# A change to a kernel

A Trainium2 kernel in Tile. Each change is traced through the code before it is run; then its result is given, and at the end why.

## The inputs

From the reference program:

~~~python
D_MODEL = 1024
BATCH = 1
SEQ = 256
DEPTH = 2
N_EVEN = (DEPTH + 1) // 2
N_ODD = DEPTH // 2
EPS = 1e-6
ROPE_THETA = 10000.0
D_FF = -(-(8 * D_MODEL) // (3 * 256)) * 256
CONV_WIDTH = D_MODEL // 2
POOL_WIDTH = D_MODEL - CONV_WIDTH
POOL_WINDOWS = (2, 4, 8, 16)
POOL_GROUP = POOL_WIDTH // len(POOL_WINDOWS)
SHORT_CONV_K = 3
EVEN_IN = 3 * CONV_WIDTH + POOL_WIDTH
HEAD_DIM = 64
NSA_WIDTH = D_MODEL // 2
NSA_HEADS = NSA_WIDTH // HEAD_DIM
NSA_KV_GROUPS = 2
GROUP_SIZE = NSA_HEADS // NSA_KV_GROUPS
KV_WIDTH = NSA_KV_GROUPS * HEAD_DIM
CMP_BLOCK = 32
CMP_STRIDE = 16
CMP_HIDDEN = 4 * HEAD_DIM
SEL_BLOCK = 64
N_SELECT = 8
WINDOW = 512
Q_BLOCK = 128
FORCE_SCORE = 1e4
NEG = -1e30
TINY = 1e-30
CONF_WIDTH = D_MODEL - NSA_WIDTH
CONF_K = 31
ODD_PARTS = (NSA_WIDTH, KV_WIDTH, KV_WIDTH, KV_WIDTH, KV_WIDTH, KV_WIDTH, KV_WIDTH,
             3 * NSA_HEADS, 2 * CONF_WIDTH)
ODD_IN = sum(ODD_PARTS)
DEPTH_2 = 1
W_BR = D_MODEL // 2
N_BRANCH = 3
MOBA_BLOCK = 256
def setup_inputs(seed=0):
    out = dict(first_inputs(seed))
    for name, value in second_inputs(seed + 1).items():
        if name != "x":
            out[name + "_2"] = value
    return out
def setup_inputs(seed=0):
    import zlib
    import numpy as np
    out = dict(_drawn_inputs(seed))
    spreads = {}
    factors = {'q_norm': 8.0,
     'k_norm': 8.0,
     'cmp_pos': 5.177,
     'conf_dw_b': 6.494,
     'conf_ln_g': 5.13,
     'conf_ln_b': 8.0,
     'ln_g_2': 8.0,
     'qk_g_2': 8.0,
     'sinks_2': 59.579,
     'rel_bias_2': 3.526}
    for name, (base, spread) in spreads.items():
        noise = np.random.default_rng([zlib.crc32(name.encode()), seed]).standard_normal(out[name].shape)
        drawn = base * np.exp(spread * noise) if base else spread * noise
        out[name] = jnp.asarray(drawn.astype(out[name].dtype))
    for name, factor in factors.items():
        out[name] = (out[name] * factor).astype(out[name].dtype)
    return out
~~~

## The kernel

This version passes the check below. Parts that the changes do not touch are left out, as marked.

~~~python
import math
from contextlib import ExitStack
import numpy as np
import concourse.bass as bass
import concourse.tile as tile
from concourse import mybir
from concourse._compat import with_exitstack
F32 = mybir.dt.float32
F32R = mybir.dt.float32r
AF = mybir.ActivationFunctionType
ALU = mybir.AluOpType
AX = mybir.AxisListType
PSUM = bass.MemoryType.PSUM
DRAM = bass.MemoryType.DRAM
P = 128
D = 1024
T = 256
KT = D // P
DFF = 2816
HD = 64
# ... lines 21 to 23 left out
NB = DFF // 256
# ... lines 25 to 27 left out
VEC = {}
_o = 0
for _n, _w in (("g_mix0", 8), ("g_ffn0", 8), ("g_mix1", 8), ("g_ffn1", 8), ("g_2", 8),
               ("conv_a", 12), ("pool_scale", 4), ("conf_dw", 124), ("conf_dw_b", 4),
               ("conf_ln_g", 4), ("conf_ln_b", 4), ("cmp_pos", 32), ("qk_g", 6)):
    VEC[_n] = (_o, _o + _w)
    _o += _w
NVEC = _o
# ... lines 36 to 40 left out
NROW = _o
def _chunks(w, cols):
    k, c = w.shape
# ... lines 44 to 46 left out
    return np.asarray(v).reshape(-1, P).T
def _bucket(dist):
    dist = np.maximum(dist, 0)
    ratio = np.log(np.maximum(dist, 1).astype(np.float32) / np.float32(16)) / np.float32(math.log(2048 / 16))
    large = np.minimum(16 + (ratio * np.float32(16)).astype(np.int32), 31)
    return np.where(dist < 16, dist, large)
def constants():
    c = {}
    c["ident"] = np.eye(P, dtype=np.float32)
    fold = np.zeros((P, P), np.float32)
    for r in range(P):
        for q in range(P):
            fold[r, q] = 1.0 if r % 64 == q % 64 else 0.0
    c["fold"] = fold
    inv = (1.0 / (np.float32(10000.0) ** (np.arange(0, HD, 2, dtype=np.float32) / np.float32(HD)))).astype(np.float32)
    ang = np.arange(T, dtype=np.float32)[:, None] * inv[None, :]
    cs = np.stack([np.cos(ang), np.sin(ang)], 1).astype(np.float32)
    c["rope"] = cs.reshape(2, P, 2, 32).transpose(1, 0, 2, 3).reshape(P, 128).copy()
    p = np.arange(P)[:, None]
    k = np.arange(T)[None, :]
    c["causal"] = np.where(k <= P + p, 0.0, BIG).astype(np.float32)
    n = np.arange(32)[None, None, :]
    pos = (np.arange(2)[None, :, None] * P + np.arange(P)[:, None, None])
    ok = (n < 15) & (16 * n + 31 <= pos)
    ok = np.concatenate([ok, ok], 2)
    c["cmp_add"] = np.where(ok, 0.0, BIG).astype(np.float32).reshape(P, 128)
    c["cmp_mul"] = ok.astype(np.float32).reshape(P, 128)
    dist = 255 - np.arange(LB)
    hot = np.zeros((33, 5, LB), np.float32)
# ... lines 76 to 78 left out
    for g, ok in enumerate(oks):
# ... lines 80 to 83 left out
def pack(x, norm_mix, norm_ffn, ffn_gate, ffn_up, ffn_down, w_in_even, conv_a, pool_w, pool_scale,
         w_out_even, w_in_odd, q_norm, k_norm, cmp_pos, cmp_w1, cmp_w2, conf_dw, conf_dw_b,
# ... lines 86 to 88 left out
    a["x"] = np.ascontiguousarray(x[0].T.reshape(KT, P, T).transpose(1, 0, 2).reshape(P, KT * T))
# ... lines 90 to 93 left out
    a["w_even_out"] = np.concatenate([w_out_even[0][512:], w_out_even[0][:512]]).reshape(KT, P, D)
# ... lines 95 to 102 left out
    kv = {n: wo[:, 512 + i * P:512 + (i + 1) * P] for i, n in enumerate(("kc", "vc", "ks", "vs", "kw", "vw"))}
# ... lines 104 to 116 left out
    qa, ka, va, ga, qb, kb, vb, gb, qc, kc, vc, gc, gl = (w2[:, off[i]:off[i + 1]] for i in range(13))
# ... lines 118 to 126 left out
    a["w_out2"] = w_out_2[0].reshape(KT, P, D)
    vec = {"g_mix0": _tiles(norm_mix[0]), "g_mix1": _tiles(norm_mix[1]),
           "g_ffn0": _tiles(norm_ffn[0]), "g_ffn1": _tiles(norm_ffn[1]), "g_2": _tiles(ln_g_2[0]),
# ... lines 130 to 134 left out
           "cmp_pos": cmp_pos[0].reshape(2, 16, P).transpose(2, 0, 1).reshape(P, 32),
           "qk_g": np.concatenate([qk_g_2[0].T, qk_g_2[0].T], 0)}
    a["vec"] = np.ascontiguousarray(np.concatenate([vec[n] for n in VEC], 1))
    cnt = np.stack([1.0 / np.minimum(np.arange(T) + 1, w) for w in WINDOWS]).astype(np.float32)
    a["cntinv"] = cnt.reshape(1, 4 * T)
    row = {"q_norm": q_norm[0], "k_norm": k_norm[0].reshape(-1), "sinks": sinks_2[0]}
    a["row"] = np.concatenate([row[n] for n in ROW])[None, :]
    a["relb"] = np.concatenate([rel_bias_2.T, np.ones((1, 40), np.float32)], 0)
    a.update(constants())
    a["odd_c"] = np.concatenate([a.pop(n) for n in ("rope", "cmp_add", "cmp_mul", "fold", "cmp_w2", "w_gt")], 1)
# ... lines 145 to 150 left out
LEAD = 4
FIRST = 2
LOADED = 4
WORDS_R = 21 * 1024
WORDS_F = 27 * 1024
UNIT = 32
ENGINES = ("pe", "act", "vec", "pool", "sp")
TASK_P = 3
DENSE_P = 5
# ... lines 160 to 166 stand in the diff
CMP_P = 2
LANES = (2, 2, 1, 2)
ATT_BANKS = 3
class Task:
    def __init__(self, gen, prio):
        self.gen, self.prio = gen, prio
        self.ready, self.eng = 0.0, None
        self.want = self.cond = None
        self.done = False
        self.last = self.out = None
class Need:
    def __init__(self, get, what=None):
        self.get, self.what = get, what
def after(*ts):
    return Need(lambda: (max((t.ready for t in ts), default=0.0), None) if all(t.done for t in ts) else None,
                [getattr(t.gen, "__name__", "") for t in ts])
# ... lines 183 to 186 left out
class Sched:
    def __init__(self):
        self.free = dict.fromkeys(ENGINES, 0.0)
        self.dma = 0.0
        self.cur_ready = self.event = 0.0
        self.tasks = []
        self.cur = None
    def spawn(self, gen, prio=None, ready=None):
        t = Task(gen, prio if prio is not None else (self.cur.prio if self.cur else TASK_P))
        c = self.cur
        if ready is not None:
            t.ready = ready
        elif c is not None:
            t.ready, t.eng = c.ready, c.eng
        self.tasks.append(t)
        self.step(t, None)
        return t
    def step(self, t, value):
        outer, self.cur = self.cur, t
# ... lines 206 to 220 left out
        self.cur = outer
# ... lines 222 to 262 left out
        self.free[e] = t.ready = s + cost
# ... lines 264 to 272 left out
        t.ready, t.eng, t.base = self.dma + latency, "dma", s
class Arena:
    def __init__(self, sched, tile, words):
        self.s, self.tile = sched, tile
        self.n = words // UNIT
        self.used = np.zeros(self.n, bool)
        self.rt = np.zeros(self.n)
        self.blocks = {}
    def __repr__(self):
        return f"<{self.tile.name} {UNIT * int((~self.used).sum())} {[UNIT * n for _, n in self.blocks.values()]}>"
    def get(self, shape, top=False):
        words = int(np.prod(shape))
        n = -(-words // UNIT)
        def get():
# ... lines 287 to 294 left out
            at = int(ok[i])
# ... lines 296 to 303 left out
    def release(self, ap, when):
        at, n = self.blocks.pop(ap.offset)
        self.used[at:at + n] = False
        self.rt[at:at + n] = when
class Banks:
    def __init__(self, tiles, quota):
        self.free = [(0.0, i) for i in range(len(tiles))]
        self.tiles, self.quota = tiles, quota
        self.kind = {}
# ... lines 313 to 334 left out
def _span(x):
    lo = x.offset % x.ap[0][0]
# ... lines 337 to 339 left out
class Engine:
    def __init__(self, sched, name, real):
        self.s, self.name, self.real = sched, name, real
# ... lines 343 to 357 left out
    return ap.tensor.name.startswith("bank")
class Pe(Engine):
    def matmul(self, o, lhsT, rhs, start, stop, tiled=False):
        n, m = size(rhs), size(lhsT)
        if rhs.dtype == F32R:
            c = max(n / 2400, 0.094 if m > 64 else 0.05) + 0.002
        elif tiled:
            c = n / 1200 + 0.02
        else:
            c = max(n / 600, 0.2 if m > 64 else 0.11) + 0.004
        self.s.op("pe", c, o, ())
        self.s.log("pe", self.real.matmul(o, lhsT=lhsT, rhs=rhs, start=start, stop=stop, skip_group_check=True))
    def transpose(self, o, x, ident):
        self.s.op("pe", x.shape[0] / 1200 + 0.002, o, ())
        self.s.log("pe", self.real.transpose(o, x, ident))
# ... lines 373 to 400 left out
    def c_memset(self, a, k):
        return 0.035 + size(a[0]) / 1200
class Sp(Engine):
    def dma_start(self, o, i, cost=None):
        n = int(np.prod(o.shape)) * 4
# ... lines 406 to 419 stand in the diff
    const = ctx.enter_context(tc.tile_pool(name="const", bufs=1))
    ps = ctx.enter_context(tc.tile_pool(name="ps", bufs=1, space=PSUM))
    dp = ctx.enter_context(tc.tile_pool(name="dp", bufs=1, space=DRAM))
    ctx.enter_context(tc.manual_schedule())
    S = Sched()
    spawn = S.spawn
    act, vec, pool = Act(S, "act", nc.scalar), Vec(S, "vec", nc.vector), Pool(S, "pool", nc.gpsimd)
    pe, sp = Pe(S, "pe", nc.tensor), Sp(S, "sp", nc.sync)
    eng = {"act": act, "vec": vec, "pool": pool}
    arena = {F32: Arena(S, const.tile([P, WORDS_F], F32, name="mem_f"), WORDS_F),
             F32R: Arena(S, const.tile([P, WORDS_R], F32R, name="mem_r"), WORDS_R)}
    banks = Banks([ps.tile([P, 512], F32, name=f"bank{i}") for i in range(8)], {"att": ATT_BANKS, "o": 2})
    def mem(*shape, dt=F32, top=False):
        return arena[dt].get(shape, top)
    def bank(kind=None):
        return banks.get(kind)
    def two(b):
        return b.rearrange("p (m t) -> p m t", m=2)
    def free(*aps):
        when = S.cur.ready
        for ap in aps:
            if psum(ap):
                banks.release(ap, when)
            else:
                arena[ap.dtype].release(ap, when)
    def bc(ap, shape):
        return ap.to_broadcast(shape)
    def f32(ap):
        return ap.bitcast(F32)
    def copy(e, o, i, scale=None):
        if e == "act":
            if scale is None:
# ... lines 452 to 454 left out
        elif scale is None:
            vec.tensor_copy(o, i)
        else:
            vec.tensor_scalar(o, i, scale, None, op0=ALU.mult)
    def mark(l):
        MODELT.append((l, dict(S.free)))
# ... lines 461 to 468 stand in the diff
        split_t, used_t = [], []
    st = Stream()
    def count(times, n):
# ... lines 472 to 478 stand in the diff
            yield "sp"
            parts = FIRST if n < 2 else 1
# ... lines 481 to 487 stand in the diff
        yield count(st.used_t, n + 1 - LEAD)
        yield count(st.split_t, n)
        wh = yield mem(HALF, dt=F32R)
        wl = yield mem(HALF, dt=F32R)
        parts = FIRST if n < 2 else 1
        w = HALF // parts
        st.wr[n] = [wh, wl, w, [None] * parts]
        def part(i):
            c = slice(i * w, (i + 1) * w)
            e = yield ("vec", "pool")
            eng[e].tensor_tensor(out=wl[:, c], in0=wf[:, c], in1=f32(wh[:, c]), op=ALU.subtract)
            st.wr[n][3][i] = S.cur.ready
        ts = []
        for i in range(parts):
            yield "act"
            if i == 0:
                st.split_t.append(S.start(S.cur, "act"))
            act.activation(wh[:, i * w:(i + 1) * w], wf[:, i * w:(i + 1) * w], AF.Copy)
            ts.append(spawn(part(i)))
        yield ts
        free(wf)
    class Half:
        def __init__(self, later=0):
            self.n = st.used + later
        def there(self, c0):
            def get():
                r = st.wr.get(self.n)
                if r is None or r[3][c0 // r[2]] is None:
                    return None
                return r[3][c0 // r[2]], None
# ... lines 518 to 529 stand in the diff
    def features_into(o, h, kts=KT, c0=0):
        for c in range(kts // 4):
            w = Half()
            for j in range(4):
                k = c0 + 4 * c + j
                yield w.there(j * 256)
                yield h.there(k)
                for m in range(2):
                    yield "pe"
                    mm3(o[:, m], w.at(j * 256 + m * P, P), h.at(k), k == 0 and m == 0, k == h.n - 1)
            w.spent()
    def features(h):
        b = yield bank()
        yield from features_into(two(b), h, h.n)
        return b
    def tokens(h):
        b = yield bank()
        o = two(b)
        for c in range(2):
            w = Half()
            for j in range(4):
                k = 4 * c + j
                yield w.there(j * 256)
                yield h.there(k)
                for t in range(2):
                    yield "pe"
                    mm3(o[:, t], h.at(k, slice(t * P, (t + 1) * P)), w.at(j * 256, 256), k == 0 and t == 0, k == KT - 1)
# ... lines 557 to 564 stand in the diff
            self.hi = yield mem(KT, T, dt=F32R, top=True)
            self.lo = yield mem(KT, T, dt=F32R, top=True)
            self.s = yield mem(2, T)
# ... lines 568 to 574 stand in the diff
            for k in (2 * j, 2 * j + 1):
                self.made[k] = spawn(self.parts(k), 0)
            self.sq.append(spawn(self.squares(j), 2))
# ... lines 578 to 583 stand in the diff
            vec.scalar_tensor_tensor(out=self.lo[:, k], in0=xT[:, k], scalar=vc(self.g, k),
                                     in1=f32(self.hi[:, k]), op0=ALU.mult, op1=ALU.subtract)
        def squares(self, j):
            xs = xT[:, 2 * j:2 * j + 2]
            if j == 0:
                yield "act"
                act.activation(self.s, xs, AF.Square)
            else:
# ... lines 592 to 596 left out
                pool.tensor_tensor(out=self.s, in0=self.s, in1=q, op=ALU.add)
                free(q)
        def stat(self):
            yield self.sq
            o = yield bank()
# ... lines 602 to 608 left out
            vec.tensor_scalar(ms, o[:, 0:2], 1.0 / D, EPS, op0=ALU.mult, op1=ALU.add)
# ... lines 610 to 613 left out
            yield "pe"
            for t in range(2):
                pe.transpose(o[:, t * P:(t + 1) * P], bc(self.rc[:, t:t + 1], [P, P]), ident)
            yield "act"
            act.activation(self.rb[:, 0], o[:, :T], AF.Copy)
            free(o, self.s)
# ... lines 620 to 625 stand in the diff
        yield "vec"
        vec.tensor_tensor(out=xT[:, 2 * n:2 * n + 2], in0=xT[:, 2 * n:2 * n + 2], in1=two(b), op=ALU.add)
        free(b)
        if nxt is not None:
            nxt.pair(n)
    def split2(hi, lo, x, scale=None):
        e = yield "act"
        act.activation(hi, x, AF.Copy, scale=1.0 if scale is None else scale)
        yield "vec"
        if scale is None:
            vec.tensor_tensor(out=lo, in0=x, in1=f32(hi), op=ALU.subtract)
        else:
            vec.scalar_tensor_tensor(out=lo, in0=x, scalar=scale, in1=f32(hi), op0=ALU.mult, op1=ALU.subtract)
    def operand(*bufs, made=None):
        return Operand([b[:, 0, k] for b in bufs for k in range(4)], [b[:, 1, k] for b in bufs for k in range(4)], made)
    def project_out(y, ks, then):
        acc = []
        for i, k in enumerate(ks[:-2]):
            w = Half()
            yield y.there(k)
            if i == 0:
                for _ in range(4):
                    acc.append((yield bank()))
            for m in range(8):
                yield w.there(m * P)
                yield "pe"
                mm3(two(acc[m // 2])[:, m % 2], w.at(m * P, P), y.at(k), i == 0 and m % 2 == 0, False)
            w.spent()
        ws = Half(), Half(1)
        for k in ks[-2:]:
            yield y.there(k)
        for n in range(4):
            for j, w in enumerate(ws):
                for m in (2 * n, 2 * n + 1):
                    yield w.there(m * P)
# ... lines 661 to 666 left out
    def ffn(nrm, nxt):
# ... lines 668 to 690 left out
        def down(blk):
            first, last = blk == 0, blk == NB - 1
# ... lines 693 to 719 left out
        for blk in range(NB):
# ... lines 721 to 733 left out
    def even(nrm, nxt):
# ... lines 735 to 743 left out
        def pooled(b, j):
# ... lines 745 to 751 left out
            cur, width = pt, 1
            res = {}
            for lev in range(1, 5):
# ... lines 755 to 759 left out
                lo = 2 * width - 1
# ... lines 761 to 765 left out
                cur, width = nx, 2 * width
# ... lines 767 to 844 left out
        vec.scalar_tensor_tensor(out=v, in0=ss, scalar=1.0 / HD, in1=bc(ec[:, :, None], [P, 2, nh]),
                                 op0=ALU.mult, op1=ALU.add)
# ... lines 847 to 850 left out
        vec.tensor_tensor(out=dst.rearrange("p t (h d) -> p t h d", h=nh), in0=b.rearrange("p t (h d) -> p t h d", h=nh),
                          in1=bc(r[:, :, :, None], [P, 2, nh, HD]), op=ALU.mult)
# ... lines 853 to 863 left out
    class Head:
        def __init__(self, hh, groups, sink=None, gate=None, prio=TASK_P):
            self.hh, self.groups, self.sink, self.gate = hh, groups, sink, gate
            self.pT = [None] * len(groups)
            self.prio = prio
            self.t = [None] * len(groups)
# ... lines 870 to 931 left out
    def values(o, pair, g, vs, left):
        while any(h.t[g] is None for h in pair):
            yield Need(lambda: (0.0, None) if all(h.t[g] is not None for h in pair) else None)
        yield [h.t[g] for h in pair]
        yield "pe"
        first, last = not left[0], left[1] == 1
        left[:] = True, left[1] - 1
        for kt in range(2):
            for hh, h in enumerate(pair):
                cols = slice(0, T) if kt == 0 else slice(P, T)
                src = h.pT[g][:, :T] if kt == 0 else h.pT[g][:, T:384]
# ... lines 943 to 945 left out
    def rope_tables(tabs, i, gain, scale):
        ct, st_ = (tabs[:, 2 * i + j].rearrange("p (t c d) -> p t c d", t=2, c=2) for j in range(2))
        cs = C["rope"].rearrange("p (t c d) -> p t c d", t=2, c=2)
        for hf in range(2):
# ... lines 950 to 954 left out
            vec.scalar_tensor_tensor(out=ct[:, :, hf], in0=cs[:, :, 0], scalar=scale, in1=g[hf],
# ... lines 956 to 958 left out
        return ct, st_
    def rotate(y, tabs, nh):
        ct, st_ = tabs
        w = yield mem(2, nh * HD)
# ... lines 963 to 970 left out
        for t in range(2):
            vec.tensor_tensor(out=y[:, t].rearrange("p (h e) -> p h e", h=nh),
                              in0=y[:, t].rearrange("p (h e) -> p h e", h=nh),
                              in1=bc(ct[:, t].rearrange("p c d -> p (c d)")[:, None, :], [P, nh, HD]), op=ALU.mult)
        vec.tensor_tensor(out=y, in0=y, in1=w, op=ALU.add)
        free(w)
    def gelu(dst, src, n):
        x = yield mem(n)
        t = yield mem(n)
        yield "act"
        act.activation(x, src, AF.Copy)
        act.activation(t, src, AF.Square)
        yield "vec"
        vec.tensor_scalar(t, t, 0.044715, 1.0, op0=ALU.mult, op1=ALU.add)
        vec.tensor_tensor(out=t, in0=t, in1=x, op=ALU.mult)
        yield "act"
        act.activation(t, t, AF.Tanh, scale=math.sqrt(2.0 / math.pi))
        yield "vec"
        vec.scalar_tensor_tensor(out=t, in0=t, scalar=1.0, in1=x, op0=ALU.add, op1=ALU.mult)
        yield "act"
        act.activation(dst, t, AF.Copy, scale=0.5)
        free(x, t)
    def odd_prep():
        consts = yield mem(960)
        S2["consts"] = consts
        yield "sp"
        sp.dma_start(consts, A["odd_c"])
        c0 = 0
        for n, w in (("rope", 128), ("cmp_add", 128), ("cmp_mul", 128), ("fold", P), ("cmp_w2", 256), ("w_gt", 192)):
            C[n] = consts[:, c0:c0 + w]
            c0 += w
        tabs = yield mem(8, P)
        S2["tabm"] = tabs
        wt = yield mem(2, 192, dt=F32R)
        S2["gtw"] = wt
        S2["tabs"] = []
        for i, (gain, sc) in enumerate(((row("q_norm"), -0.125), (row("k_norm")[:, 0:64], 1.0),
                                        (row("k_norm")[:, 64:128], 1.0), (None, 1.0))):
            yield "vec"
            S2["tabs"].append(rope_tables(tabs, i, gain, sc))
        yield from split2(wt[:, 0], wt[:, 1], C["w_gt"])
    def odd(nrm, nxt):
        h = nrm.h
        yield S2["prep"]
        y_att = yield mem(2, 4, T, dt=F32R, top=True)
        y_conf = yield mem(2, 4, T, dt=F32R, top=True)
        tq, tks, tkw, tkc = S2["tabs"]
        M = {"made": [None] * 8}
        K = 31
        zc = yield mem(4, T, top=True)
        zp4 = yield mem(4, K - 1 + T, top=True)
        def conv(b, i):
            yield nrm.there()
            u = yield mem(2, T)
            yield "vec"
            vec.tensor_tensor(out=u, in0=two(b), in1=nrm.rb2, op=ALU.mult)
# ... lines 1027 to 1031 left out
            vec.scalar_tensor_tensor(out=zp[:, K - 1:], in0=u[:, 1], scalar=1.0, in1=u[:, 0], op0=ALU.add, op1=ALU.mult)
# ... lines 1033 to 1035 left out
            act.activation(z, zp[:, K - 1:], AF.Identity, scale=vc("conf_dw", 31 * i + 30), bias=vc("conf_dw_b", i))
# ... lines 1037 to 1039 left out
        def tap(e, i, k, o):
            src, w = zp4[:, i, k:k + T], vc("conf_dw", 31 * i + k)
# ... lines 1042 to 1049 left out
        def taps_pool(i, ks):
# ... lines 1051 to 1056 left out
            def add(t):
                yield "pool"
                pool.tensor_tensor(out=acc, in0=acc, in1=t, op=ALU.add)
                free(t)
# ... lines 1061 to 1077 left out
        def conformer(ts):
# ... lines 1079 to 1112 left out
            for t in range(2):
                pe.transpose(row2[:, t * P:(t + 1) * P], bc(rc[:, t:t + 1], [P, P]), ident)
            def channel(i):
# ... lines 1116 to 1120 left out
                if e == "act":
                    act.activation(z, z, AF.Identity, scale=vc("conf_ln_g", i), bias=vc("conf_ln_b", i))
                else:
                    vec.tensor_scalar(z, z, vc("conf_ln_g", i), vc("conf_ln_b", i), op0=ALU.mult, op1=ALU.add)
# ... lines 1125 to 1127 left out
                vec.scalar_tensor_tensor(out=z, in0=t, scalar=1.0, in1=z, op0=ALU.add, op1=ALU.mult)
                free(t)
                yield from split2(y_conf[:, 0, i], y_conf[:, 1, i], z, 0.5)
            M["made"][4:] = [spawn(channel(i), CONF_P + i / 16) for i in range(4)]
            yield M["made"][4:]
            free(zc, small, b2)
        def kv_tokens(b):
            yield nrm.there()
            kvc = yield mem(2, 2, P)
            o = two(b)
            for t in range(2):
                e = yield ("act", "vec")
                copy(e, kvc[:, t].rearrange("p a b -> p (a b)"), o[:, t], nrm.rc[:, t:t + 1])
            free(b)
            kc = yield mem(2, P)
            yield "vec"
            vec.tensor_copy(kc, kvc[:, :, 0])
# ... lines 1145 to 1225 stand in the diff
            yield "act"
# ... lines 1227 to 1246 stand in the diff
            y = yield mem(2, 256)
            yield from heads_rstd(two(b), nrm.ec, 4, y)
            free(b)
            yield from rotate(y, tq, 4)
            yield from transposed(y, 2, qT[:, 2 * j:2 * j + 2])
            free(y)
        def k_heads(b):
            yield nrm.there()
            y = yield mem(2, 256)
            yield from heads_rstd(two(b), nrm.ec, 4, y)
            free(b)
            ts = [spawn(rotate(y[:, :, 128 * i:128 * i + 128], (tks, tkw)[i], 2)) for i in range(2)]
            yield ts
            yield from transposed(y, 2, kT)
            free(y)
        def v_heads(b):
            yield nrm.there()
            o = two(b)
# ... lines 1265 to 1268 left out
        def gates():
            gth, gtl = S2["gtw"][:, 0], S2["gtw"][:, 1]
            b = yield bank()
            for k in range(KT):
                c = slice(24 * k, 24 * k + 24)
                yield "pe"
                mm3(b[:24, :T], (gth[:, c], gtl[:, c]), h.at(k), k == 0, k == KT - 1)
# ... lines 1276 to 1279 left out
            o = two(b)
# ... lines 1281 to 1290 left out
        def cmp_probs(ts):
# ... lines 1292 to 1334 left out
            M["pcT"] = pcT
        def pair(i):
            need = ("k", "v", "g", "q0" if i < 2 else "q1")
            yield Need(lambda: (0.0, None) if all(n in done for n in need) else None)
            yield [done[n] for n in need]
            if i >= LANES[0]:
                yield Need(lambda: (0.0, None) if i - LANES[0] in ran else None)
                yield ran[i - LANES[0]]
            ob = yield bank("o")
            o = ob[:, :T]
            pv, left = [], [False, 3]
            for w in range(2):
                hs = [Head(hh, [(qT[:, i], kT[:, w], C["causal"])],
                           gate=gt[:, :, (hh * 4 + i) * 3 + 1 + w], prio=S.cur.prio) for hh in range(2)]
                hts = [spawn(hd.run()) for hd in hs]
                vs = [lambda kt, c0=w * 128 + hh * HD: V[:, kt, c0:c0 + HD] for hh in range(2)]
                pv.append(spawn(values(o, hs, 0, vs, left)))
# ... lines 1352 to 1356 left out
            pr = slice((i % 2) * 64, (i % 2) * 64 + 64)
            yield "pe"
            pe.matmul(o, lhsT=M["vblk"][pr], rhs=M["pcT"][pr, i // 2], start=False, stop=True)
            yield from split2(y_att[:, 0, i], y_att[:, 1, i], o)
            free(ob)
        kT = yield mem(2, T)
        V = yield mem(2, T)
        qT = yield mem(4, T)
        gt = yield mem(2, 24)
# ... lines 1366 to 1372 stand in the diff
        def later():
# ... lines 1374 to 1380 stand in the diff
        M["made"][:4] = [spawn(pair(i), TASK_P + i / 16) for i in range(4)]
        lt = spawn(later(), TASK_P)
        ct = []
        call = spawn(cmp_all(), CMP_P)
        for c in ODD_SEQ:
# ... lines 1386 to 1396 stand in the diff
        yield done["g"]
        nrm.end()
        yield from nxt.begin()
        y = operand(y_att, y_conf, made=M["made"])
        yield from project_out(y, ODD_OUT, lambda b, n: residual(b, n, nxt))
        free(y_att, y_conf, qT, kT, V, gt, M["vblk"], M["pcT"], M["kcT"], S2["consts"], S2["tabm"], S2["gtw"])
        nrm.close()
    def bias_tables():
        d = dp.tile([40, 32, LB], F32, name="bias_d")
        hots = yield mem(5, LB)
        yield "sp"
        sp.dma_start(hots[:33], A["hot"].rearrange("p (g d) -> p g d", g=5))
        ts = []
        for g in range(5):
            b = yield bank()
            yield "pe"
            pe.matmul(b[:8, :LB], lhsT=C["relb"][:, 8 * g:8 * g + 8], rhs=hots[:33, g], start=True, stop=True)
# ... lines 1414 to 1417 left out
            yield "sp"
            sp.dma_start(d[8 * g:8 * g + 8], bc(t[:8], [8, 32, LB]), cost=1.5)
# ... lines 1420 to 1423 left out
    def bias_load(h0, step_):
        b = yield mem(2, T)
        yield "sp"
        src = S2["bias"][:, :, :]
        for a in range(4):
            sp.dma_start(b[32 * a:32 * a + 32], bass.AP(
                tensor=src.tensor, offset=src.offset + h0 * 32 * LB + 127 - 32 * a,
                ap=[[LB - 1, 32], [32 * LB * step_, 2], [1, T]]), cost=0.4)
        return b
    def second(nrm):
# ... lines 1434 to 1456 left out
        def project(gi):
# ... lines 1458 to 1460 left out
            ts = []
# ... lines 1462 to 1469 left out
        def project_c():
# ... lines 1471 to 1473 left out
            ts = []
# ... lines 1475 to 1482 left out
        def silu_gate():
# ... lines 1484 to 1497 left out
            ts = []
# ... lines 1499 to 1502 left out
        def heads(bt, groups, sgt, biases, deps, lanes, shared=False, sinks=False):
            sg, st_ = sgt
            made = [None] * 4
# ... lines 1506 to 1515 left out
            def pair(i):
# ... lines 1517 to 1525 left out
                for hh in range(2):
                    hd = hh * 4 + i if shared else 2 * i + hh
# ... lines 1528 to 1546 left out
            def whole():
# ... lines 1548 to 1605 left out
        for g in range(3):
            x_, d_ = yield from project(2)
            gb.append(x_)
# ... lines 1609 to 1619 left out
        y = operand(*fin, made=[m for m in mg[2] for _ in range(2)])
        ot = out.rearrange("p (k t) -> p k t", k=KT)
        def store(b, n):
            yield from residual(b, n, None)
            yield "sp"
            sp.dma_start(ot[:, 2 * n:2 * n + 2], xT[:, 2 * n:2 * n + 2])
        yield from project_out(y, range(KT), store)
    for i in range(8):
        plan(A["w_even"][i])
    seq.extend(A["w_even_out"][k] for k in range(KT))
    def plan_ffn(l):
        for b in range(NB):
            plan(A[f"gate{l}"][b])
            plan(A[f"up{l}"][b])
            if b:
                plan(A[f"down{l}"][b - 1])
        plan(A[f"down{l}"][NB - 1])
# ... lines 1637 to 1646 stand in the diff
        for c in range(4):
            plan(A["w_in2"][33 + 4 * i + c])
            seq.append(A["w_br"][4 * i + c])
    for c in list(range(6)) + [27, 28] + list(range(6, 24)) + [29, 30, 24, 25, 26, 31, 32]:
        plan(A["w_in2"][c])
    plan_branch(0)
    plan_branch(1)
    plan_branch(2)
    seq.extend(A["w_out2"][k] for k in range(KT))
    C = {}
    vecs = const.tile([P, NVEC], F32, name="vecs")
    xT = const.tile([P, KT, T], F32, name="xT")
    ident = const.tile([P, P], F32, name="ident")
    C["row"] = const.tile([P, NROW], F32, name="rows")
    C["causal"] = const.tile([P, T], F32, name="causal")
    C["relb"] = const.tile([33, 40], F32, name="relb")
    ones_c = const.tile([P, 1], F32, name="ones_c")
    half = const.tile([P, 8], F32, name="half")
    warm = const.tile([P, 1], F32, name="warm")
    def vc(n, i=None):
        a, b = VEC[n]
        return vecs[:, a:b] if i is None else vecs[:, a + i:a + i + 1]
# ... lines 1669 to 1675 stand in the diff
        vec.memset(half, -0.5)
        mark("even")
        act.activation(warm, ones_c, AF.Copy)
        yield from n0.begin()
        def first(j):
            yield Need(lambda: (0.0, None) if st.issued > j else None)
            yield "sp"
            if j == 0:
                sp.dma_start(vecs, A["vec"])
            sp.dma_start(xT[:, 2 * j:2 * j + 2], A["x"][:, 512 * j:512 * j + 512].rearrange("p (k t) -> p k t", k=2))
            n0.pair(j)
        spawn(loader(), 1, 0.0)
        for j in range(4):
            spawn(first(j), 0, 0.0)
        def consts():
            yield Need(lambda: (0.0, None) if len(n0.sq) == 4 else None)
            yield "sp"
            sp.dma_start(ident, A["ident"])
            sp.dma_start(C["row"], A["row"].to_broadcast([P, NROW]))
            sp.dma_start(C["causal"], A["causal"])
            sp.dma_start(C["relb"], A["relb"])
        spawn(consts(), 2, 0.0)
        yield from even(n0, nf0)
# ... lines 1699 to 1701 left out
        yield from ffn(nf0, n1)
        mark("odd")
        yield from odd(n1, nf1)
        mark("ffn1")
        yield from ffn(nf1, n2)
        mark("second")
        yield S2["tabt"]
        yield from second(n2)
# ... lines 1710 to 1731 left out
~~~

## The check

Each version is built for the chip and then run in the instruction-level simulator with its race detector on. The run must end, and the outputs must be finite and agree with the reference within bounds. A version can fail by a data race, a semaphore race, a deadlock, NaN or inf, wrong values, a read of memory that it has not written, or a refusal by the build. The simulator fills memory that was never written with NaN and refuses most reads of bytes that still belong to an earlier tile. Tile gives a tile its slot at its first write; tiles of one tag take their slots in the order in which the code first writes them, while other ready work may be reordered; a deadlock over slots is found when the kernel is built.

## Change 1, to the kernel above

~~~diff
--- before.py
+++ after.py
@@ -160,7 +160,8 @@
 FILL_P = 9
 TAPS_P = 2.5
 POOL_TAPS = (12, 12, 12, 12)
-ODD_SEQ = ('q0', 'c0', 'k', 'c3', 'q1', 'g', 'kv', 'c1', 'c2', 'v', 'h0', 'h1')
+ODD_SEQ = ('q0', 'c0', 'k', 'c3', 'q1', 'g', 'kv', 'c1', 'c2', 'v', 'h')
+PLAIN = ()
 ODD_W = {"kv": 0, "q0": 1, "q1": 2, "k": 3, "v": 4, "c0": 5, "c1": 6, "c2": 7, "c3": 8}
 ODD_OUT = (4, 5, 6, 7, 0, 1, 2, 3)
 CONF_P = 3
@@ -406,14 +407,14 @@
         self.s.transfer(n / 360e3 if cost is None else cost)
         self.real.dma_start(o, i)
 class Operand:
-    def __init__(self, hi, lo, made):
-        self.hi, self.lo, self.made = hi, lo, made
+    def __init__(self, hi, lo, made, x=None):
+        self.hi, self.lo, self.made, self.x = hi, lo, made, x
         self.n = len(hi)
     def there(self, k):
         m = self.made
         return Need(lambda: (m[k].ready, None) if m[k] is not None and m[k].done else None, "operand")
     def at(self, k, s=slice(None)):
-        return self.hi[k][:, s], self.lo[k][:, s]
+        return self.hi[k][:, s], self.lo[k][:, s], self.x and self.x[k][:, s]
 @with_exitstack
 def block_kernel(ctx: ExitStack, tc: tile.TileContext, A, out):
     nc = tc.nc
@@ -461,8 +462,12 @@
         MARKS.append((l, nc.vector.memset(half[:, 0:1], -0.5).ins.name))
     HALF = 1024
     seq = []
-    def plan(src):
-        seq.extend(src[:, i * HALF:(i + 1) * HALF] for i in range(2))
+    plain = set()
+    def plan(src, whole=False):
+        for i in range(src.shape[1] // HALF):
+            if whole:
+                plain.add(len(seq))
+            seq.append(src[:, i * HALF:(i + 1) * HALF])
     class Stream:
         used = issued = 0
         wr = {}
@@ -472,7 +477,7 @@
         return Need(lambda: None if len(times) < n else ((times[n - 1] if n > 0 else 0.0), None))
     def loader():
         for n in range(len(seq)):
-            yield count(st.split_t, n + 1 - LOADED)
+            yield count(st.split_t, n + 1 - LOADED) if n not in plain else count(st.used_t, n - 1 - LEAD)
             if 0 < n < 4:
                 yield Need(lambda: (0.0, None) if len(n0.sq) > n - 1 else None)
             wf = yield mem(HALF)
@@ -481,7 +486,11 @@
             w = HALF // parts
             for i in range(parts):
                 sp.dma_start(wf[:, i * w:(i + 1) * w], seq[n][:, i * w:(i + 1) * w], cost=1.46 / parts)
-            spawn(splitter(n, wf), lambda n=n: (0, 2, 4, 8)[min(max(n - st.used, 0), 3)])
+            if n in plain:
+                st.wr[n] = [wf, None, HALF, [S.cur.ready]]
+                st.split_t.append(S.free["sp"])
+            else:
+                spawn(splitter(n, wf), lambda n=n: (0, 2, 4, 8)[min(max(n - st.used, 0), 3)])
             S.cur.ready, S.cur.eng = S.free["sp"], "sp"
             st.issued += 1
     def splitter(n, wf):
@@ -518,12 +527,18 @@
             return Need(get, "weights")
         def at(self, c0, w):
             wh, wl = st.wr[self.n][:2]
-            return wh[:, c0:c0 + w], wl[:, c0:c0 + w]
+            return wh[:, c0:c0 + w], None if self.n in plain else wl[:, c0:c0 + w]
         def spent(self):
-            free(*st.wr.pop(self.n)[:2])
+            wh, wl = st.wr.pop(self.n)[:2]
+            free(wh)
+            if wl is not None:
+                free(wl)
             st.used += 1
             st.used_t.append(S.cur.ready)
     def mm3(o, a, b, first, last):
+        if a[1] is None or b[1] is None:
+            pe.matmul(o, lhsT=a[-1] if a[1] is not None else a[0], rhs=b[-1] if b[1] is not None else b[0], start=first, stop=last)
+            return
         pe.matmul(o, lhsT=a[0], rhs=b[0], start=first, stop=False)
         pe.matmul(o, lhsT=a[1], rhs=b[0], start=False, stop=False)
         pe.matmul(o, lhsT=a[0], rhs=b[1], start=False, stop=last)
@@ -557,8 +572,8 @@
             w.spent()
         return b
     class Norm:
-        def __init__(self, g):
-            self.g = g
+        def __init__(self, g, whole=False):
+            self.g, self.whole = g, whole
             self.sq = []
             self.made = [None] * KT
         def begin(self):
@@ -568,7 +583,10 @@
             self.cols = yield mem(6)
             self.rb = yield mem(1, T)
             self.t = None
-            self.h = Operand([self.hi[:, k] for k in range(KT)], [self.lo[:, k] for k in range(KT)], self.made)
+            if self.whole:
+                self.x = yield mem(KT, T, top=True)
+            self.h = Operand([self.hi[:, k] for k in range(KT)], [self.lo[:, k] for k in range(KT)], self.made,
+                             [self.x[:, k] for k in range(KT)] if self.whole else None)
         def there(self):
             return Need(lambda: (self.t.ready, None) if self.t and self.t.done else None, "norm")
         def pair(self, j):
@@ -578,6 +596,11 @@
             if j == 3:
                 self.t = spawn(self.stat(), 1)
         def parts(self, k):
+            if self.whole:
+                yield "vec"
+                vec.tensor_scalar(self.x[:, k], xT[:, k], vc(self.g, k), None, op0=ALU.mult)
+                yield from split2(self.hi[:, k], self.lo[:, k], self.x[:, k])
+                return
             yield "act"
             act.activation(self.hi[:, k], xT[:, k], AF.Copy, scale=vc(self.g, k))
             yield "vec"
@@ -620,6 +643,8 @@
             self.rb2 = bc(self.rb, [P, 2, T])
         def end(self):
             free(self.hi, self.lo)
+            if self.whole:
+                free(self.x)
         def close(self):
             free(self.cols, self.rb)
     def residual(b, n, nxt):
@@ -1145,81 +1170,88 @@
             def flat(i):
                 if i == 0:
                     yield from rotate(kc, tkc, 2)
-                fh = yield mem(16, P, dt=F32R)
                 ff = yield mem(16, 64)
                 yield "pool"
                 pool.memset(ff, 0.0)
                 tok = kc if i == 0 else kvc[:, :, 1]
+                tb = yield bank()
+                yield "pe"
                 for g in range(2):
-                    to = yield bank()
-                    yield "pe"
                     for t in range(2):
                         for q in range(2):
-                            pe.matmul(to[q * HD:(q + 1) * HD, t * P:(t + 1) * P],
-                                      lhsT=tok[:, t, g * HD:(g + 1) * HD], rhs=ident, start=True, stop=True, tiled=True)
-                    yield "vec"
-                    for par in range(2):
-                        pp = slice(par * HD, par * HD + HD)
-                        a, _ = VEC["cmp_pos"]
-                        tv = to[pp, :T].rearrange("p (n jj r) -> p n jj r", jj=8, r=2)
-                        for jh in range(2):
-                            src = tv[:, jh:jh + 15, :, par].rearrange("p n jj -> p jj n")
-                            pos = vecs[pp, a + i * 16 + jh * 8:a + i * 16 + jh * 8 + 8]
-                            vec.tensor_tensor(out=ff[pp, jh * 8:jh * 8 + 8, g * 32:g * 32 + 15], in0=src,
+                            pe.matmul(tb[q * HD:(q + 1) * HD, g * T + t * P:g * T + (t + 1) * P],
+                                      lhsT=tok[:, t, g * HD:(g + 1) * HD], rhs=ident, start=g == 0 and t == 0,
+                                      stop=True, tiled=True)
+                for par in range(2):
+                    pp = slice(par * HD, par * HD + HD)
+                    a, _ = VEC["cmp_pos"]
+                    tv = tb[pp].rearrange("p (g n jj r) -> p g n jj r", g=2, jj=8, r=2)
+                    fv = ff[pp].rearrange("p j (g n) -> p g j n", g=2)
+                    for jh in range(2):
+                        pos = vecs[pp, a + i * 16 + jh * 8:a + i * 16 + jh * 8 + 8]
+                        yield "vec"
+                        for g in range(2):
+                            vec.tensor_tensor(out=fv[:, g, jh * 8:jh * 8 + 8, 0:15],
+                                              in0=tv[:, g, jh:jh + 15, :, par].rearrange("p n jj -> p jj n"),
                                               in1=bc(pos[:, :, None], [HD, 8, 15]), op=ALU.add)
-                    free(to)
-                for c in range(2):
-                    s = slice(8 * c, 8 * c + 8)
-                    yield from split2(fh[:, s, :64], fh[:, s, 64:], ff[:, s])
-                free(ff)
-                M["fh", i], M["fht", i] = fh, S.cur.ready
-            ts = [spawn(flat(i)) for i in range(2)]
-            yield ts
+                free(tb)
+                M["ff", i] = ff
+            yield [spawn(flat(i)) for i in range(2)]
             free(kc, kvc)
-        def hidden(i):
-            yield Need(lambda: (M["fht", i], None) if ("fh", i) in M else None)
-            fh = M["fh", i]
+        def hidden():
+            yield kvt[0]
             b = yield bank()
             for c in range(4):
-                w = Half()
+                ws = Half(), Half(1)
                 for k in range(4):
                     jj = 4 * c + k
-                    f = fh[:, jj]
-                    yield w.there(k * 256)
-                    wh, wl = w.at(k * 256, 256)
+                    for w in ws:
+                        yield w.there(k * 256)
                     yield "pe"
-                    pe.matmul(b[:, :256], lhsT=f, rhs=wh, start=jj == 0, stop=False)
-                    pe.matmul(b[0:64, :256], lhsT=f[:, :64], rhs=wl, start=False, stop=jj == 15)
-                w.spent()
-            free(fh)
+                    for i, w in enumerate(ws):
+                        pe.matmul(b[i * HD:(i + 1) * HD, :256], lhsT=M["ff", i][:, jj], rhs=w.at(k * 256, 256)[0],
+                                  start=jj == 0, stop=jj == 15, tiled=True)
+                for w in ws:
+                    w.spent()
+            free(M["ff", 0], M["ff", 1])
             return b
-        def compressed(b, i):
+        def compressed(b):
             hd = yield mem(256)
             e = yield ("vec", "act")
             copy(e, hd, b[:, :256])
             free(b)
             b = yield bank()
+            o = b.rearrange("p (m i r) -> p m i r", m=2, i=2)
             yield "pe"
             for m in range(2):
-                pe.matmul(b[:, m * P:(m + 1) * P], lhsT=hd[:, m * P:(m + 1) * P], rhs=C["fold"], start=True, stop=True)
-            g = yield mem(2, P)
-            yield from gelu(g.rearrange("p a b -> p (a b)"), b[:, :256], 256)
+                for i in range(2):
+                    r = slice(i * HD, (i + 1) * HD)
+                    pe.matmul(o[:, m, i], lhsT=hd[r, m * P:(m + 1) * P], rhs=C["fold"][r], start=m == 0 and i == 0,
+                              stop=True)
+            g = yield mem(2, 2, P)
+            yield from gelu(g.rearrange("p a b c -> p (a b c)"), b, 512)
+            free(b, hd)
+            b = yield bank()
             yield "pe"
-            for m in range(2):
-                pe.matmul(b[:, 256:256 + HD], lhsT=g[:, m], rhs=C["cmp_w2"][:, (2 * i + m) * HD:(2 * i + m + 1) * HD],
-                          start=m == 0, stop=m == 1)
-            free(hd, g)
-            co = b[:, 256:256 + HD]
+            for i in range(2):
+                for m in range(2):
+                    pe.matmul(b[:, i * HD:(i + 1) * HD], lhsT=g[:, m, i],
+                              rhs=C["cmp_w2"][:, (2 * i + m) * HD:(2 * i + m + 1) * HD],
+                              start=m == 0 and i == 0, stop=m == 1)
+            free(g)
+            co = b[:, 0:HD]
+            def values_block():
+                blk = M["vblk"] = yield mem(P)
+                yield "pool"
+                pool.memset(blk, 0.0)
+                yield "vec"
+                for q in range(4):
+                    vec.tensor_copy(blk[32 * q:32 * q + 32, 64 * (q % 2):64 * (q % 2) + 64],
+                                    b[32 * q:32 * q + 32, HD:2 * HD])
+            vt = spawn(values_block())
             blk = yield mem(P)
             yield "pool"
             pool.memset(blk, 0.0)
-            if i == 1:
-                yield "vec"
-                for q in range(4):
-                    vec.tensor_copy(blk[32 * q:32 * q + 32, 64 * (q % 2):64 * (q % 2) + 64], co[32 * q:32 * q + 32])
-                M["vblk"] = blk
-                free(b)
-                return
             sq = yield mem(HD)
             kn = yield mem(HD)
             ss = yield mem(1)
@@ -1227,20 +1259,23 @@
             act.activation(sq, co, AF.Square)
             yield "vec"
             vec.tensor_reduce(ss, sq, axis=AX.X, op=ALU.add)
+            yield "vec"
             vec.tensor_scalar(ss, ss, 1.0 / HD, EPS, op0=ALU.mult, op1=ALU.add)
             yield "pool"
             pool.tensor_tensor(out=ss, in0=ss, in1=half[:, 0:1], op=ALU.pow)
             yield "vec"
             vec.scalar_tensor_tensor(out=kn, in0=co, scalar=ss, in1=row("k_norm")[:, 128:192],
                                      op0=ALU.mult, op1=ALU.mult)
+            yield "vec"
             for g2 in range(2):
                 vec.tensor_copy(blk[32 * g2:32 * g2 + 32, 64 * g2:64 * g2 + 64], kn[32 * g2:32 * g2 + 32])
             yield "pe"
-            pe.transpose(b[:, :64], blk[:64], ident[:64, :64])
+            pe.transpose(b[:, P:P + 64], blk[:64], ident[:64, :64])
             kcT = yield mem(64)
             yield "vec"
-            vec.tensor_copy(kcT, b[:, :64])
+            vec.tensor_copy(kcT, b[:, P:P + 64])
             M["kcT"] = kcT
+            yield vt
             free(b, sq, kn, ss, blk)
         def q_heads(b, j):
             yield nrm.there()
@@ -1366,7 +1401,7 @@
         yield "pool"
         pool.memset(zp4[:, :, :K - 1], 0.0)
         cs = {}
-        done, hid = {}, {}
+        done, kvt = {}, []
         jobs = {"kv": kv_tokens, "q0": lambda b: q_heads(b, 0), "q1": lambda b: q_heads(b, 1), "k": k_heads,
                 "v": v_heads}
         cmp_, ran = Task(None, 0), {}
@@ -1374,7 +1409,7 @@
             yield Need(lambda: (0.0, None) if len(cs) == 4 else None)
             spawn(conformer([cs[f"c{i}"] for i in range(4)]), CONF_P)
         def cmp_all():
-            yield Need(lambda: (0.0, None) if len(ct) == 2 and "q0" in done and "q1" in done and "g" in done else None)
+            yield Need(lambda: (0.0, None) if ct and "q0" in done and "q1" in done and "g" in done else None)
             yield from cmp_probs(ct + [done["q0"], done["q1"], done["g"]])
             cmp_.done = True
             cmp_.ready = S.cur.ready
@@ -1386,11 +1421,13 @@
             if c in jobs:
                 b = yield from tokens(h)
                 done[c] = spawn(jobs[c](b), TASK_P)
+                if c == "kv":
+                    kvt.append(done[c])
             elif c == "g":
                 done[c] = spawn(gates(), TASK_P)
-            elif c[0] == "h":
-                b = yield from hidden(int(c[1]))
-                ct.append(spawn(compressed(b, int(c[1])), CMP_P))
+            elif c == "h":
+                b = yield from hidden()
+                ct.append(spawn(compressed(b), CMP_P))
             else:
                 b = yield from features(h)
                 cs[c] = spawn(conv(b, int(c[1])), TASK_P)
@@ -1637,10 +1674,11 @@
     plan_ffn(0)
     for c in ODD_SEQ:
         if c in ODD_W:
-            plan(A["w_odd"][ODD_W[c]])
-        elif c[0] == "h":
-            for i in range(2):
-                plan(A["cmp_w1"][2 * int(c[1]) + i])
+            plan(A["w_odd"][ODD_W[c]], c in PLAIN)
+        elif c == "h":
+            for j in range(4):
+                for i in range(2):
+                    plan(A["cmp_w1"][2 * i + j // 2][:, (j % 2) * HALF:(j % 2 + 1) * HALF], True)
     seq.extend(A["w_odd_out"][k] for k in ODD_OUT)
     plan_ffn(1)
     def plan_branch(i):
@@ -1669,7 +1707,7 @@
     def row(n):
         a, b = ROW[n]
         return C["row"][:, a:b]
-    n0, nf0, n1, nf1, n2 = (Norm(g) for g in ("g_mix0", "g_ffn0", "g_mix1", "g_ffn1", "g_2"))
+    n0, nf0, n1, nf1, n2 = (Norm(g, g == "g_mix1") for g in ("g_mix0", "g_ffn0", "g_mix1", "g_ffn1", "g_2"))
     def main():
         yield "vec"
         vec.memset(ones_c, 1.0)
~~~

### Trace

1. Hunks in order.
- `ODD_SEQ`: 'h0','h1' become one 'h'; `PLAIN = ()`.
- `Operand` gains `x`; `at` returns a triple.
- `plan(src, whole)` records whole chunks in `plain`.
- `loader`: a plain chunk skips `splitter`, waits on `used_t`, stores `wf` in `st.wr[n]`.
- `Half.at`, `spent`: `wl` may be None.
- `mm3`: one-matmul path when a low part is None.
- `Norm`: `whole` allocates `self.x` (8×256 words, F32 arena), written in `parts`, freed in `end`.
- `flat`: one bank `tb` for both g, new start flags, no `fh`.
- `hidden`: one bank, two column halves, plain weights.
- `compressed`: one call, K=64 matmuls with `C["fold"][r]`, gelu over 512, second bank, `values_block`.
- `kvt`, `cmp_all`, job loop, plan of `cmp_w1`, `n1` made whole.

2. Plan against use. Each new `plan` call gets a 1024-column slice, so one `seq` entry: order (j0,i0), (j0,i1), (j1,i0) … (j3,i1), eight entries. Before, h0 took `cmp_w1[0]` and `[1]`, two halves each, so chunk c of i was `cmp_w1[2i + c//2]`, half c%2. The new index `2 * i + j // 2`, half `j % 2`, is the same chunk. In `hidden`, c=0 takes `Half()` = p and `Half(1)` = p+1; two `spent()` calls advance `st.used` by 2; c=3 takes p+6, p+7. Weights and i agree.

3. Can the loader stall? A plain chunk n needs `len(used_t) >= n - 5`. The pair for c=0 needs 'v' partly spent only; p+7 needs p+1 spent, which precedes its use. For p+8 (not plain), `count(st.split_t, n + 1 - LOADED)` needs p+5 entries, and plain chunks append to `split_t` at load. Its splitter needs `used_t` of p+5, met once c=2 is spent. Appends may come out of index order, but only the length gates. Up to six 4 KiB plain buffers sit in the F32 arena beside `self.x` (8 KiB); the arena total at that point cannot be formed from the printed lines. No cycle appears.

4. `mm3` and `Operand.at`. `PLAIN` is empty and the `cmp_w1` chunks go straight to `pe.matmul`, so `a[1]` and `b[1]` are never None and the new branch is dead. `self.x and self.x[k][:, s]` tests a list or None. The three-matmul path reads indices 0 and 1 only.

5. `Norm.parts` with `whole`. VectorE writes `self.x[:, k]` = xT·g, then `split2` writes hi on ScalarE and lo = x − hi. `nxt.begin()` allocates `self.x`; `pair` runs from `residual` afterwards, as for hi and lo. Every read of x follows its write in the same task, and the values equal the former split.

6. `flat`, written-bits. Order: (g0,t0,q0) start, partitions 0–63, columns 0–127; (g0,t0,q1) start, partitions 64–127. The Trainium skill, page "PSUM — Partial Sum Buffer", states that a first matmul clears the bits of the whole bank on the quadrants it writes, and a later matmul without the flag overwrites where the bit is clear. The two starts cover different quadrants. (g0,t1) writes 128–255, (g1,t0) 256–383, (g1,t1) 384–511, each onto clear bits. All eight have K=128 from partition 0, one row tile. All 512 columns are written before VectorE reads.

7. `flat`, views. `tv` is g=2, n=16, jj=8, r=2: 512. `tv[:, g, jh:jh + 15, :, par]` reaches n=15 at jh=1, in range; shape [64, 8, 15]. `fv[:, g, jh*8:jh*8+8, 0:15]` is column g·32+0..14 of row j, as before. `pool.memset(ff, 0.0)` covers the rest. `hidden` waits on `kvt[0]`, which ends after both `flat` tasks, so `M["ff", i]` exists.

8. `hidden`. `lhsT=M["ff", i][:, jj]` is [128, 64] fp32, rhs [128, 256] fp32, output partitions 0–63 for i=0 and 64–127 for i=1. At jj=0 both start, on disjoint quadrants; jj=1…15 accumulate. These are column tiles with the same 128 rows, which may share a bank. `hd` copies all 128 partitions, all written.

9. `compressed`, fold matmuls. `o` splits the bank as m·256 + i·128. By hand:
- m0,i0: `hd[0:64, 0:128]`, `fold[0:64]`, columns 0–127, start.
- m0,i1: `hd[64:128, 0:128]`, `fold[64:128]`, columns 128–255.
- m1,i0: rows 0–63, columns 256–383.
- m1,i1: rows 64–127, columns 384–511.
The arithmetic holds: `fold[r, q]` is 1 where r%64 equals q%64, so each block is the transposed half, duplicated, and the bits are clear after the single start. Both operands start on the same partition, which is legal.

10. Are those four writes ordered? The old matmul took all 128 rows of `hd`. Now K=64, and the Trainium skill, page "TensorE: Matmul & The Clock Gate", states that the row tile follows the start partition of the operands and that matmuls in distinct row groups run concurrently, starting a few nanoseconds apart. i=0 is row tile 0 and i=1 is row tile 64. Both write partitions 0–127 (M=128) of the same bank `b`. The PSUM page states that different row tiles must not access one bank at once, that software has to synchronise them, and that two such writes into one bank × quadrant raise the collision error. The four matmuls follow a single `yield "pe"` with nothing between them. Their column ranges are disjoint and they only read `hd` and `fold`, and within one tile Tile gives two TensorE instructions queue order only, so nothing puts a wait between them; program order fixes start and end order but leaves them overlapping. This is a bank conflict, on every schedule.

11. Does the unchanged `pair` matmul do likewise? `lhsT=M["vblk"][pr]` has 64 rows, but it is one row-tile write per bank, onto the bytes `o` that earlier matmuls wrote. It pairs no two disjoint row tiles and says nothing for step 10.

12. Second projection. `gelu` reads all 512 columns, all written. In the new bank: (i0,m0) start, columns 0–63; (i0,m1) adds; (i1,m0) overwrites 64–127 on clear bits; (i1,m1) adds. K=128 throughout. `cmp_w2` indices 0,1,2,3 match the old `2 * i + m`.

13. Readers of that bank. `values_block` reads columns 64–127 on VectorE, `act.activation(sq, co, AF.Square)` reads 0–63 on ScalarE, and the transpose writes 128–191. These are different engines on one tile, which Tile serialises per bank. The transpose clears bits only, so the data at 64–127 stay. `yield vt` precedes `free(b, ...)`, and `M["vblk"]` is set before `ct` completes.

14. Weighing. Indices, flags and first writes close in steps 2 to 9, 12 and 13. Arena pressure in step 3 is only possible and cannot be summed. The fault of step 10 is certain from the printed lines: two row tiles write one bank back to back with no wait. The version should build and then be stopped for a PSUM bank conflict at the (m0,i1) fold matmul.

Verdict before the run: it fails with a data race (chance of passing: 27 in 100).

### Result

The version failed with a data race.

~~~text
PsumBankConflict: PSUM bank conflict (core 0): PE WRITE(bank7_74) and the earlier PE WRITE(bank7_74) both use PSUM bank 7, partitions 0-31, and nothing orders them: the earlier instruction is PE instruction #2775 and engine PE is only synchronized with PE instructions through #2773. PSUM collision: two Tensor Engine matmuls from different row tiles (stationary operands at SBUF partitions 0 and 64, tiling mode 64x128) write the same PSUM bank quadrant (partitions 0-127 and 0-127) without ordering. The PE array runs different row tiles of one tiling mode concurrently; on trn2 this is NRT error 1004 (PSUM_COLLISION) at 4 or more fp32 columns per matmul and silently wrong sums at 1-2 columns.
Prior Instruction I-3850 :  PE Matmult wait:S[DVE_49]>=438 out=[dt.float32@bank7_74_set:[[512, 128], [1, 128]]] in=[dt.float32@mem_f_65_set+9664:[[27648, 64], [1, 128]], dt.float32@mem_f_65_set+32:[[27648, 64], [1, 128]]] start_tensor_calc=True stop_tensor_calc=True tile_size=(64, 128) tile_position=(0, 0) 
Current Instruction I-3851 :  PE Matmult out=[dt.float32@bank7_74_set+128:[[512, 128], [1, 128]]] in=[dt.float32@mem_f_65_set+1779136:[[27648, 64], [1, 128]], dt.float32@mem_f_65_set+1769504:[[27648, 64], [1, 128]]] start_tensor_calc=False stop_tensor_calc=True tile_size=(64, 128) tile_position=(64, 0)  update:S[PE_49]+=2
~~~

## Trying a fix

Step 10 found this. I-3850 is the (m0,i0) fold matmul at row tile 0, I-3851 the (m0,i1) one at row tile 64, its output at +128 of bank7_74. A repair needs one row tile for all: K=128 against `ident` columns selects each half without extra memory.

~~~diff
--- before.py
+++ after.py
@@ -1226,7 +1226,7 @@
             for m in range(2):
                 for i in range(2):
-                    r = slice(i * HD, (i + 1) * HD)
-                    pe.matmul(o[:, m, i], lhsT=hd[r, m * P:(m + 1) * P], rhs=C["fold"][r], start=m == 0 and i == 0,
-                              stop=True)
+                    for d in range(2):
+                        pe.matmul(o[:, m, i, d * HD:(d + 1) * HD], lhsT=hd[:, m * P:(m + 1) * P],
+                                  rhs=ident[:, i * HD:(i + 1) * HD], start=m == 0 and i == 0 and d == 0, stop=True)
             g = yield mem(2, 2, P)
             yield from gelu(g.rearrange("p a b c -> p (a b c)"), b, 512)
~~~

All eight writes now take 128 rows, so they share one row tile and queue order suffices. Column j of each block receives `hd[i * HD + j]`, twice, exactly what `fold` gave; all `hd` rows are written. One start clears the bank, and the 64-column blocks are disjoint and fill its 512 columns. No new tile is needed. Remaining risks are a later fault in the rewritten projection, or a shifted order from changed cost estimates; both look small. Chance of passing: 87 in 100.

The patched version passed the check.

The pass confirms the single row tile and the values of the run, though not a chip, where the patched version was not run. The patch cures the fault: eight 128-row matmuls replace four 64-row ones, giving up the overlap of the two row tiles. One row tile for all is one repair, not the only one, as "A repair needs" has it: separate banks or a wait would also keep the writes apart. The rest of the change stays. No printed line now reads `C["fold"]`, which `odd_prep` still loads. No other printed place shows the same slip.

## Why change 1 failed

The rule stands in the Trainium skill, page "PSUM — Partial Sum Buffer": different row tiles may not use one bank at once, and software must order them. Before the change, `hd[:, m * P:(m + 1) * P]` took all 128 rows, so both fold matmuls used a single row tile.

A chip would be harmed: the same page reports error 1004 from 4 fp32 columns per matmul, and these write 128 (not run on a chip).

The trace in hindsight. Step 10 decided it; step 14 named the matmul that the message reports.

Step 3 is false in "The pair for c=0 needs 'v' partly spent only": chunk p+1 waits for `n - 1 - LEAD` = p−4 entries, chunks up to p−5, the end of 'c1'; neither 'c2' nor 'v' need be spent. The finding of no cycle stands.

The arena doubt of step 3 is settled for this schedule: the failing version built, and the patched version, which asks for no further words, passed. No second fault showed.

Step 2 rested on the left-out packing of `cmp_w1`, step 11 on the left-out matmul of `values`; the patched version keeps both, which settles them for the simulator alone.

To carry over. When a change slices matmul operands to fewer than 128 rows, list each matmul's operand start partition, bank and output quadrants. Two row tiles of one tiling mode writing one bank × quadrant need a cure such as separate banks or quadrants, a wait or an explicit drain, or one row tile for both, as full-row matmuls give; disjoint columns do not protect them.
